# A change to a kernel

A Trainium2 kernel in Tile. Each change is traced through the code before it is run; then its result is given, and at the end why.

## The inputs

From the reference program:

~~~python
D_MODEL = 2048
BATCH = 1
SEQ = 512
DEPTH = 1
CTX_LEN = 256
GRID_W = 64
HEAD_DIM = 128
ATT_W = (3 * D_MODEL) // 4
N_Q_HEADS = ATT_W // HEAD_DIM
N_KV_HEADS = 4
Q_PER_KV = N_Q_HEADS // N_KV_HEADS
KV_W = N_KV_HEADS * HEAD_DIM
FNET_W = D_MODEL // 4
N_FNET_GROUPS = 4
FNET_GROUP = FNET_W // N_FNET_GROUPS
ROPE_THETA = 10000.0
ROPE_AXIS_DIM = HEAD_DIM // 2
ROPE_NFREQ = ROPE_AXIS_DIM // 2
Q_BLOCK = 128
EPS = 1e-6
OFF_Q = 0
OFF_K = OFF_Q + ATT_W
OFF_V = OFF_K + KV_W
OFF_ZA = OFF_V + KV_W
OFF_UB = OFF_ZA + ATT_W
OFF_ZB = OFF_UB + FNET_W
OFF_GA = OFF_ZB + FNET_W
OFF_GB = OFF_GA + D_MODEL
IN_W = OFF_GB + D_MODEL
R_ZA = 0
R_UB = OFF_UB - OFF_ZA
R_ZB = OFF_ZB - OFF_ZA
R_GA = OFF_GA - OFF_ZA
R_GB = OFF_GB - OFF_ZA
kernel_name = "hybrid_gqa_fnet_gated_dit_block"
_drawn_inputs = setup_inputs
def setup_inputs(seed: int = 0) -> dict:
    key = jax.random.key(seed)
    ks = jax.random.split(key, 16)
    f32 = jnp.float32
    nrm = lambda k, shape, s: jax.random.normal(k, shape, f32) * s
    return {
        "x": nrm(ks[0], (BATCH, SEQ, D_MODEL), 1.0),
        "c": nrm(ks[1], (BATCH, D_MODEL), 1.0),
        "ctx": nrm(ks[2], (BATCH, CTX_LEN, D_MODEL), 1.0),
        "c_ctx": nrm(ks[3], (D_MODEL,), 1.0),
        "w_ada": nrm(ks[4], (DEPTH, D_MODEL, 3 * D_MODEL), D_MODEL ** -0.5),
        "b_ada": nrm(ks[5], (DEPTH, 3 * D_MODEL), 0.01),
        "norm_g": 1.0 + nrm(ks[6], (DEPTH, D_MODEL), 0.01),
        "w_in": nrm(ks[7], (DEPTH, D_MODEL, IN_W), D_MODEL ** -0.5),
        "q_norm_g": 1.0 + nrm(ks[8], (DEPTH, HEAD_DIM), 0.01),
        "k_norm_g": 1.0 + nrm(ks[9], (DEPTH, HEAD_DIM), 0.01),
        "w_proj_a": nrm(ks[10], (DEPTH, ATT_W, D_MODEL), ATT_W ** -0.5),
        "w_proj_b": nrm(ks[11], (DEPTH, FNET_W, D_MODEL), FNET_W ** -0.5),
        "w_out": nrm(ks[12], (DEPTH, D_MODEL, D_MODEL), D_MODEL ** -0.5),
        "final_g": 1.0 + nrm(ks[13], (D_MODEL,), 0.01),
    }
def setup_inputs(seed=0):
    import zlib
    import numpy as np
    out = dict(_drawn_inputs(seed))
    spreads = {}
    factors = {'ctx': 5.043,
     'b_ada': 8.0,
     'norm_g': 8.0,
     'q_norm_g': 8.0,
     'k_norm_g': 8.0,
     'final_g': 5.567}
    for name, (base, spread) in spreads.items():
        noise = np.random.default_rng([zlib.crc32(name.encode()), seed]).standard_normal(out[name].shape)
        drawn = base * np.exp(spread * noise) if base else spread * noise
        out[name] = __import__('jax').numpy.asarray(drawn.astype(out[name].dtype))
    for name, factor in factors.items():
        out[name] = (out[name] * factor).astype(out[name].dtype)
    return out
~~~

## The kernel

This version passes the check below. Parts that the changes do not touch are left out, as marked.

~~~python
from contextlib import ExitStack
import numpy as np
import concourse.bass as bass
import concourse.tile as tile
from concourse import mybir
from concourse._compat import with_exitstack
from concourse.masks import make_identity
F32 = mybir.dt.float32
F32R = mybir.dt.float32r
ACT = mybir.ActivationFunctionType
ALU = mybir.AluOpType
AX = mybir.AxisListType
PSUM = bass.MemoryType.PSUM
DRAM = bass.MemoryType.DRAM
P = 128
D = 2048
T = 512
C = 256
KK = D // P
HD = 128
NH = 12
# ... lines 22 to 30 left out
NS = len(START)
GROUPS = [(0, 1), (1, 1), (2, 2), (4, 4), (8, 4), (12, 4)]
RAW = 4
HL, MORE_HL = 3, 2
FORMS = ("Z5", "S2", "S3", "S4")
# ... lines 36 to 42 left out
NQZ, NGATE = 3, 4
CHUNKS = (0, 2, 1, 3)
LOADED = {"P1": ("Z5",), "P2": ("S2", "S3")}
BRANCH_A, BRANCH_B = (0, 1, 2, 3, 4, 5), (6, 7)
# ... lines 47 to 50 left out
def start_pieces():
    off, r = 0, []
    for kb, nk in GROUPS:
        per = 8 // nk
        new = [(kb, nk, t, min(per, NS - t)) for t in range(0, NS, per)]
        if kb == 0:
            new = [(0, 1, 0, 2), (0, 1, 2, 6)]
# ... lines 58 to 64 left out
def block_kernel(ctx, tc, xT, ctxT, x, c_row, w_ss, w_gate, vecs, qkg, rope, dft_c, dft_s,
# ... lines 66 to 68 left out
    def region(name, side="left", **kw):
        st = ExitStack()
        return st, st.enter_context(tc.tile_pool(name=name, bufs=1, side=side, **kw))
    const = sb("const")
    hm = sb("hm", KK)
    wp = sb("wp")
    bst, bpool = region("bpool", "right")
    rc = bpool.tile([P, C], F32, name="rc")
    dsc = ctx.enter_context(tc.tile_pool(name="dsc", bufs=1, space=DRAM))
    gs = dsc.tile([KK, P], F32, name="gs")
# ... lines 79 to 82 left out
    f_d = dsc.tile([4, P, 8, 256], F32, name="f_d")
# ... lines 84 to 86 left out
    def uid(s):
        cnt[0] += 1
        return f"{s}{cnt[0]}"
    turns = {}
    def slot(pool, shape, dt=F32):
        n = turns[pool] = turns.get(pool, -1) + 1
        return pool.tile([P] + list(shape), dt, tag=f"s{n % KK}", bufs=1, name=uid("s"))
# ... lines 94 to 96 left out
        return ps.tile(list(shape), F32, tag="b1", bufs=4, name=uid("pb"))
# ... lines 98 to 101 left out
        return nc.vector.tensor_tensor(lo, src, hi.bitcast(F32), op=ALU.subtract)
    todo, ahead = [], []
    chain, left = [], [0] * 4
    raw_pools, hl_pools = [(wp, RAW, "raw", RAW)], [wp] * HL
    class Piece:
        def __init__(self, key, parts, cols, n, kind="wp", stage=None, pc=0, nxt=None, dst=None, off=False):
# ... lines 108 to 112 left out
    def start_load():
# ... lines 114 to 120 left out
        free = [p for p in raw_pools for _ in range(p[1] - used.count(p))]
# ... lines 122 to 124 left out
        for p, src in zip(free, e.parts):
            raw = p[0].tile([P, 1024], F32, tag=p[2], bufs=p[3], name=uid("wr"))[:, : e.cols]
# ... lines 127 to 133 left out
    def load_more():
        while todo and len(ahead) < 8 and start_load():
            pass
# ... lines 137 to 149 left out
    def split_piece(e):
        if e.out is not None or e.kind == "raw":
            return
        raws = [r for _, r in e.raws]
# ... lines 154 to 158 left out
        hi, lo = e.dst() if e.dst else hl_tiles()
# ... lines 160 to 162 left out
        else:
            hi, lo = hi[:, : e.cols], lo[:, : e.cols]
# ... lines 165 to 171 left out
    def get(key):
        load_more()
        turn = [e for e in ahead if not e.aside]
        assert turn[0].key == key, (turn[0].key, key)
        for e in turn[: len(hl_pools)]:
            split_piece(e)
        load_more()
        e = turn[0]
        ahead.remove(e)
        free.extend(p[0::2] for p, _ in e.raws if p in retired)
        return e.raws[0][1] if e.kind == "raw" else e.out
# ... lines 183 to 188 left out
    free, retired, home = [], [], {}
    def slot_tile(p, shape, dt):
        return p[0].tile([P] + list(shape), dt, tag=p[1], bufs=1, name=uid("s"))
    def take(shape, dt=F32, pool=None):
        p = next((p for p in free if p[0] is pool), free[0])
        free.remove(p)
        t = slot_tile(p, shape, dt)
        home[id(t)] = p, t
        return t
    def give(*ts):
        free.extend(home.pop(id(t))[0] for t in ts)
    def mm3(o, ah, al, bh, bl, start, stop, cont=False):
        nc.tensor.matmul(o, ah, bh, start=start, stop=False, skip_group_check=cont)
        nc.tensor.matmul(o, ah, bl, start=False, stop=False, skip_group_check=cont)
        nc.tensor.matmul(o, al, bh, start=False, stop=stop, skip_group_check=cont)
# ... lines 204 to 211 left out
    small = const.tile([P, 6 * KK], F32, name="small")
    nc.sync.dma_start(small, vecs)
    cvt, bada, ng = small[:, : 2 * KK], small[:, 2 * KK : 5 * KK], small[:, 5 * KK :]
    bsc1 = const.tile([P, KK], F32, name="bsc1")
    nc.vector.tensor_scalar(bsc1, bada[:, KK : 2 * KK], 1.0, None, op0=ALU.add)
    shift = const.tile([P, KK, 2], F32, name="shift")
    gain = const.tile([P, KK, 2], F32, name="gain")
    gcol = const.tile([P, KK], F32, name="gcol")
    gparts = const.tile([P, 2 * KK], F32, name="gparts")
    pairs = []
    hhi = [None] * KK
    hlo = [None] * KK
    for p in start_pieces():
        stream(("start", p), w_start[p[0] : p[0] + P * p[1]].rearrange("(p c) -> p c", p=P), p[1], p[2 + 1])
    for q in range(2):
        stream(("dfts", q), dft_s[:, q], 1024, 2, "raw")
    stream(("dftc", 0), dft_c, 256, 1, "raw")
    for w, half in ((0, 0), (0, 1), (1, 1)):
        for pc in range(8):
            stream(("kv", w, half, pc), w_kv[w, pc], 1024, 2)
    s_tiles = []
    whole = {}
    def load_form(f, h, q=None):
        if (f, h) not in whole:
            return False
        i = FORM_ROWS.index(f)
        (q or nc.sync).dma_start(whole[f, h], f_d[i, :, 4 * h : 4 * h + 4, :])
# ... lines 239 to 245 stand in the diff
        what = next(p[2] for p in PRODUCTS if p[0] == name)
        for pc in range(4):
            key = (name, g, pc)
            part = lambda i: w[CHAIN[i][0], CHAIN[i][1], pc]
            if isinstance(what, tuple):
                off = name == "P7"
                stream(key, [w[a, b, pc] for a, b in what], 1024, 2, pc=pc, nxt=part(3) if off else None, off=off)
            else:
                stream(key, [part(what)] if what in by_dve else [], 1024, 2, stage=what, pc=pc,
                       nxt=part(what + 1) if what < 2 and what + 1 not in by_dve else None)
                todo[-1].first = part(0)
    flat = lambda v: v.rearrange("p t c -> p (t c)")
    def stream_keys(g):
        stream(("K", g), k_d[g], NKEY, 1, dst=lambda: tiles(g))
        stream(("V", g), flat(v_d[g]), NKEY, KT, dst=lambda: tiles(g))
    DONE = {"P2": (0, 0), "P7": (1, 1), "Q3": (0, 1), "Q4": (1, 0)}
    for g in range(NQZ + NGATE):
        for name in ONE_GROUP:
            if (g, name) == (NQZ + NGATE - 1, "Q4"):
# ... lines 265 to 268 left out
    for i in range(2):
        stream(("b", i), flat(b_d[i]), 1024, 2, dst=lambda: tiles("b"))
    for n, j in enumerate(CHUNKS):
        for pc in BRANCH_B:
            stream(("pab", j, pc), w_pab[j, pc], 1024, 2)
        if n + 1 < NKV:
            stream_keys(n + 1)
    S = {}
    for n, j in enumerate(CHUNKS):
        for pc in BRANCH_A:
            stream(("pab", j, pc), w_pab[j, pc], 1024, 2)
    for name in OUT_GROUP:
        stream_product(name, 8, w_o[1], BY_DVE_OUT)
        if name in DONE:
            half, c = DONE[name]
            stream(("x", half, 2 + c), flat(x[half, 2 + c]), 1024, 1, "raw")
    for name in ONE_GROUP:
        stream_product(name, 9, w_o[0], BY_DVE_OUT)
        half, c = {"P2": (0, 0), "P7": (1, 1), "Q3": (1, 0)}.get(name, (0, 0))
# ... lines 288 to 310 left out
    nc.scalar.activation(ce, cvt, ACT.Exp, scale=-1.0)
# ... lines 312 to 318 left out
        acc = bank2()
# ... lines 320 to 337 left out
        acc = bank2()[:, :T]
# ... lines 339 to 354 left out
        acc = bank()
# ... lines 356 to 362 left out
    def make_h(hi, lo, src, rr, kb, j, pool, n):
        tmp = pool.tile([P, n], F32, tag="htmp", bufs=2, name=uid("ht"))
        first = nc.vector.scalar_tensor_tensor(tmp, src, gain[:, kb, j : j + 1], rr, op0=ALU.mult, op1=ALU.mult)
        nc.scalar.activation(hi, tmp, ACT.Identity, bias=shift[:, kb, j : j + 1])
# ... lines 367 to 377 left out
    def columns(acc, kb):
# ... lines 379 to 381 left out
        for i in range(2):
            turned = nc.tensor.transpose(sp[:, P * i : P * i + P], o[:, P * i : P * i + P], ident)
# ... lines 384 to 391 left out
        for _ in range(n):
            nc.tensor.matmul(wacc[:, :256], ones, src, start=True, stop=True)
    def start_work():
# ... lines 395 to 402 left out
        for p in start_pieces():
            kb, nk, t, nt = p[2:]
            wh, wl = get(("start", p))
            if t >= 0:
                for i in range(nt):
                    acc = bank()
                    c = slice(P * i, P * i + P)
                    for k in range(nk):
                        mm3(acc, wh[:, k, c], wl[:, k, c], hhi[kb + k], hlo[kb + k], k == 0, k == nk - 1)
                    keep(pt(t + i), acc, kb == 0)
                    yield 3 * nk
            else:
                if kb in begins:
                    vacc = [bank() for _ in range(4)]
                for i in range(4):
                    c = slice(P * i, P * i + P)
                    for k in range(nk):
                        mm3(vacc[i], hhi[kb + k][:, c], hlo[kb + k][:, c], wh[:, k, :], wl[:, k, :],
# ... lines 421 to 423 left out
                    yield 3 * nk
    def modulation(kb):
        acc = bank2()
        matvec(acc, [wada.pop((kb, h), None) or wada_load(kb, h) for h in range(2)])
        sp = columns(acc, kb)
        nc.vector.tensor_scalar(shift[:, kb, :], sp[:, 0, :], bada[:, kb : kb + 1], None, op0=ALU.add)
        nc.vector.tensor_scalar(gain[:, kb, :], sp[:, 1, :], bsc1[:, kb : kb + 1], ng[:, kb : kb + 1],
                                op0=ALU.add, op1=ALU.mult)
# ... lines 432 to 436 left out
    def form_row(j):
        f = pap.tile([P, 4, 256], F32, tag="f4", bufs=1, name=uid("f4"))
        v = pap.tile([P, 2, 256], F32, tag="f2", bufs=1, name=uid("f2"))
        for kb, t in ((j, f[:, 0:2, :]), (j + 8, v)):
            nc.vector.tensor_tensor(t, *(w[kb].bitcast(F32).rearrange("p (i c) -> p i c", i=2) for w in (hhi, hlo)),
                                    op=ALU.add)
        s3, z5, s2, s4 = (f[:, i, :] for i in range(4))
        nc.vector.tensor_tensor(s3, s3, z5, op=ALU.subtract)
# ... lines 445 to 451 stand in the diff
        if kb:
            modulation(kb)
        if kb % 2 == 0:
            pairs.append([hm_tile([P, 2, T], F32R, name=uid(n)) for n in ("hh", "hl")])
        hhi[kb], hlo[kb] = (t[:, kb % 2, :] for t in pairs[-1])
        ins = make_h(hhi[kb], hlo[kb], xt[:, kb, :], rx if kb else rx0[0], kb, 0, pap, T)
        if kb == 0:
            nc.scalar.copy(rx, rx0[0])
            split_piece(ahead[0])
            with tc.issue_after(ins[1].ins):
                for e in ahead[1:3]:
                    split_piece(e)
        full = max([k + n for k, n in GROUPS if k + n <= kb] or [0])
        owed = 36 * full
# ... lines 466 to 475 stand in the diff
    for t in range(4):
        nc.gpsimd.dma_start(v_d[:, :, t, :].rearrange("g p d -> p g d"), vals[:, t, :].rearrange("p (g d) -> p g d", g=4))
    hX, lX = (lambda k: hhi[k]), (lambda k: hlo[k])
    fn, fnp = region("fn")
    uh = fnp.tile([P, 4, T], F32R, name="uh")
    ul = fnp.tile([P, 4, T], F32R, name="ul")
    fch = fnp.tile([P, 2, 256], F32R, name="fch")
    fsq = fnp.tile([P, 2, 2, 2, T], F32R, name="fsq")
    def halves(g):
        u2 = fnp.tile([P, T], F32, tag="u2", bufs=2, name=uid("u2"))
        nc.vector.tensor_tensor(u2[:, :256], part[:, g, :256], part[:, g, 256:], op=ALU.add)
# ... lines 487 to 489 left out
    for q in range(2):
        split_from(get(("dfts", q)).rearrange("p (m n) -> p m n", m=2), fsq[:, 0, q], fsq[:, 1, q])
    raw = get(("dftc", 0))
    split_from(raw, fch[:, 0, :], fch[:, 1, :])
# ... lines 494 to 496 left out
    def channels(g):
        ah = fnp.tile([P, 4, 256], F32R, tag="ah", bufs=2, name=uid("ah"))
        al = fnp.tile([P, 4, 256], F32R, tag="al", bufs=2, name=uid("al"))
        for m2 in range(2):
            acc = bank()
            for i in range(2):
                mt = 2 * m2 + i
                s = slice(mt * P, (mt + 1) * P)
                mm3(acc[:, 256 * i : 256 * i + 256], uh[:, g, s], ul[:, g, s], fch[:, 0, :], fch[:, 1, :], True, True)
            split_from(acc.rearrange("p (i n) -> p i n", i=2), ah[:, 2 * m2 : 2 * m2 + 2, :], al[:, 2 * m2 : 2 * m2 + 2, :])
        AH[g] = ah, al
    def positions(g):
        ah, al = AH.pop(g)
        acc = bank()
        for e in range(2):
            o = acc[:, 256 * e : 256 * e + 256]
            n = slice(256 * e, 256 * e + 256)
            for a in range(2):
                c = slice(128 * a, 128 * a + 128)
                for r in range(2):
                    mm3(o, ah[:, 2 * e + r, c], al[:, 2 * e + r, c], fsq[:, 0, a, r, n], fsq[:, 1, a, r, n],
                        a == 0 and r == 0, a == 1 and r == 1)
        alt = lambda v: v.rearrange("p (s e) -> p e s", e=2)
        nc.vector.scalar_tensor_tensor(alt(bb[:, g, :]), acc.rearrange("p (e s) -> p e s", e=2), 1.0 / 256.0,
                                       alt(part[:, 4 + g, :]), op0=ALU.mult, op1=ALU.mult)
    crs, crp = region("cr", "right")
    def ct_load(q):
        ct = crp.tile([P, 2, C], F32, tag="ct", bufs=2, name=uid("ct"))
        nc.sync.dma_start(ct, ctxT[:, q : q + 2, :])
        return ct[:, 0, :], ct[:, 1, :]
    def gate_b(g):
        z = part[:, 4 + g, :]
        e = fnp.tile([P, T], F32, tag="sil", bufs=2, name=uid("e"))
        nc.scalar.activation(e, z, ACT.Sigmoid)
        nc.vector.tensor_tensor(z, z, e, op=ALU.mult)
# ... lines 532 to 537 left out
            channels(g + 2)
    squares(ct_load, C, rc, lambda: crp.tile([P, C], F32, tag="sq", bufs=4, name=uid("sq")),
            crp.tile([P, C], F32, name="run"))
    crs.close()
    fn.close()
    for i in range(2):
        nc.gpsimd.dma_start(b_d[i], bb[:, 2 * i : 2 * i + 2, :])
    pst.close()
# ... lines 546 to 552 stand in the diff
    kr, krp = region("kr", "right")
    ropek = krp.tile([P, 2, 4, HD], F32, name="ropek")
    gt = krp.tile([P, 2, HD], F32, name="gt")
    nc.scalar.dma_start(ropek, rope)
    nc.scalar.dma_start(gt, qkg[:, 2:4, :])
    for a in range(2):
        nc.vector.tensor_tensor(ropek[:, a], ropek[:, a], gt[:, None, a, :].broadcast_to([P, 4, HD]), op=ALU.mult)
    def context_rows(kb):
        ct = cpp.tile([P, 2, C], F32, tag="ct", bufs=2, name=uid("ct"))
# ... lines 562 to 564 left out
    def head_rstd(src, pool):
        sq = pool.tile([P, 4, HD], F32, tag="sq", bufs=1, name=uid("sq"))
        nc.scalar.activation(sq, src, ACT.Square)
        ss = pool.tile([P, 4], F32, tag="ss", bufs=2, name=uid("ss"))
        nc.vector.tensor_reduce(ss, sq, axis=AX.X, op=ALU.add)
        nc.gpsimd.tensor_scalar(ss, ss, 1.0 / HD, EPS, op0=ALU.mult, op1=ALU.add)
        nc.gpsimd.tensor_tensor(ss, ss, mhalf[:, 0:4], op=ALU.pow)
        return ss
    def key_rows(acc, t):
        rr = head_rstd(acc, krp)
        kn = krp.tile([P, 4, HD], F32, tag="kn", bufs=1, name=uid("kn"))
        if t < 4:
            cosb = ropek[:, 0, t, None, :].broadcast_to([P, 4, HD])
            nc.vector.tensor_tensor(kn, acc, cosb, op=ALU.mult)
            t2 = krp.tile([P, 4, HD], F32, tag="sq", bufs=1, name=uid("t2"))
            r5 = lambda v: v.rearrange("p h (a f j) -> p h a f j", a=2, f=2)
            for f in range(2):
                sinb = ropek[:, 1, t, None, :].broadcast_to([P, 4, HD])
                nc.vector.tensor_tensor(r5(t2)[:, :, :, f, :], r5(acc)[:, :, :, 1 - f, :],
                                        r5(sinb)[:, :, :, f, :], op=ALU.mult)
            nc.vector.tensor_tensor(kn, kn, t2, op=ALU.add)
        else:
            nc.vector.tensor_tensor(kn, acc, gt[:, None, 0, :].broadcast_to([P, 4, HD]), op=ALU.mult)
        nc.vector.tensor_tensor(kn, kn, rr[:, :, None].broadcast_to([P, 4, HD]), op=ALU.mult)
        return kn
    def key_turn(kn, t):
        s = slice(t * P, (t + 1) * P)
        tp = bank()
        for h in range(4):
            nc.tensor.transpose(tp[:, h * P : (h + 1) * P], kn[:, h, :], ident)
        kt = krp.tile([P, 4, P], F32, tag="kt", bufs=2, name=uid("kt"))
        nc.scalar.copy(kt, tp.rearrange("p (h d) -> p h d", h=4))
        nc.gpsimd.dma_start(k_d[:, :, s].rearrange("g p s -> p g s"), kt)
    keys, kn = [], None
    for which, half in ((0, 0), (0, 1), (1, 1)):
        toks = range(3 * half, 3 * half + 3) if which == 0 else (4, 5)
        b = bank2()
        accs = [b[:, :512], b[:, 512:], bank()]
        for pc in range(8):
            wh, wl = get(("kv", which, half, pc))
            if half == 0:
                context_rows(2 * pc)
            for k in range(2):
                kk = 2 * pc + k
                for a, t in zip(accs, toks):
                    s = slice(t * P, (t + 1) * P) if t < 4 else slice((t - 4) * P, (t - 3) * P)
                    xh, xl = (hhi[kk][:, s], hlo[kk][:, s]) if t < 4 else (hch[:, kk, s], hcl[:, kk, s])
                    mm3(a, xh, xl, wh[:, k, :], wl[:, k, :], kk == 0, kk == KK - 1)
            if keys and pc in (1, 3, 5):
                a, t = keys.pop(0)
# ... lines 615 to 617 left out
        for a, t in zip(accs, toks):
            a = a.rearrange("p (h d) -> p h d", h=4)
            if which == 1:
                vt = krp.tile([P, 4, P], F32, tag="kt", bufs=2, name=uid("vt"))
                nc.scalar.copy(vt, a)
                nc.gpsimd.dma_start(v_d[:, :, t, :].rearrange("g p d -> p g d"), vt)
            else:
                keys.append((a, t))
        if keys:
            kn = key_rows(*keys[0])
    kr.close()
# ... lines 629 to 647 stand in the diff
    jobs = []
    def job():
        if jobs:
            jobs.pop(0)()
    class Banks:
        def __init__(self):
            self.b = [pair("y") for _ in range(2)]
        def __getitem__(self, i):
            return self.b[i[1]][i[0], 0, i[2]]
    class Group:
        def __init__(self, g, forms, new, done, tags, last=None):
            self.g, self.forms, self.new, self.done, self.tags, self.last = g, forms, new, done, tags, last
            self.acc, self.V = {}, None
        def mm(self, a, form, j, t, w, start, stop, cont=False):
            s = slice(t * P, (t + 1) * P)
            ah, al = self.forms[form][j]
            mm3(a[:, t, :], ah[:, s], al[:, s], w[0][:, j % 2, :], w[1][:, j % 2, :],
                start, stop, cont)
        def run(self, name):
            form, which = next((f, c) for n, f, _, c in PRODUCTS if n == name)
            start = which not in self.acc
            if start:
                self.acc[which] = Banks() if self.last and which == "c" else pair(self.tags[which])
            a = self.acc[which]
            if name == "Q4" and self.last:
                return self.finish(a, form)
            for pc in range(4):
                w = get((name, self.g, pc))
# ... lines 676 to 679 left out
                for f, h in between(self.g, name, pc):
                    self.forms[f][4 * h : 4 * h + 4] = split_form(whole.pop((f, h)), fm)
                job()
            sub = lambda o, x, y: nc.vector.tensor_tensor(o, x, y, op=ALU.subtract)
            if name == "P1":
                self.X = self.new()
                nc.scalar.copy(self.X, a)
            elif name == "Q5":
                self.Y = self.new()
                nc.scalar.copy(self.Y, a)
            elif name == "P2":
                self.done(0, 0, a, None)
            elif name == "Q6":
                self.V = self.new()
                sub(self.V, a, self.X)
                sub(self.Y, self.V, self.Y)
            elif name == "P7" and self.last:
# ... lines 697 to 699 left out
            elif name == "P7":
                sub(self.V, self.V, a)
                self.done(1, 1, self.V, self.V)
            elif name == "Q3":
                if not self.last:
                    sub(self.X, a, self.X)
                self.done(0, 1, a if self.last else self.X, self.X)
            elif name == "Q4":
                sub(self.Y, a, self.Y)
                self.done(1, 0, self.Y, self.Y)
        def finish(self, a, form):
            w = []
            for t in range(2):
                for j in range(8):
                    if len(w) <= j // 2:
                        w.append(get(("Q4", self.g, j // 2)))
                        job()
                        job()
                    self.mm(a, form, j, t, w[j // 2], False, j == 7, cont=True)
                self.last(self.Y, a, t)
    def gate_done(half, c, v, t):
        t = new_ev() if t is None else t
# ... lines 722 to 732 stand in the diff
    def rotations():
        gq = new_q()[:, 0, 0:2, :]
        nc.scalar.dma_start(ropeq, rope)
        nc.scalar.dma_start(gq, qkg[:, 0:2, :])
        for a in range(2):
            nc.vector.scalar_tensor_tensor(ropeq[:, a], ropeq[:, a], HD ** -0.5,
                                           gq[:, None, a, :].broadcast_to([P, 4, HD]), op0=ALU.mult, op1=ALU.mult)
    sums = shift.rearrange("p k j -> p (k j)")
    stats = gain.rearrange("p k j -> p (k j)")
    def qz_done(half, c, v, t):
        if c:
            e = pair("x" if half else "y")
            nc.scalar.activation(e, v, ACT.Tanh, scale=0.5)
            nc.vector.scalar_tensor_tensor(v, e, 1.0, v, op0=ALU.add, op1=ALU.mult)
            r = v.rearrange("p t (h d) -> p t h d", h=4)
        else:
            v = v.rearrange("p t (h d) -> p t h d", h=4)
            r, t2 = new_q(), pair("y").rearrange("p t (h d) -> p t h d", h=4)
            ss = sums[:, 8 * half : 8 * half + 8]
            r5 = lambda w: w.rearrange("p h (a f j) -> p h a f j", a=2, f=2)
            for b in range(2):
                cosb, sinb = (ropeq[:, i, 2 * half + b, None, :].broadcast_to([P, 4, HD]) for i in range(2))
                for h in range(4):
                    nc.scalar.activation(t2[:, b, h, :], v[:, b, h, :], ACT.Square,
                                         accum_out=ss[:, 4 * b + h : 4 * b + h + 1])
                nc.vector.tensor_tensor(r[:, b], v[:, b], cosb, op=ALU.mult)
                for f in range(2):
                    nc.vector.tensor_tensor(r5(t2[:, b])[:, :, :, f, :], r5(v[:, b])[:, :, :, 1 - f, :],
                                            r5(sinb)[:, :, :, f, :], op=ALU.mult)
            nc.gpsimd.tensor_scalar(ss, ss, 1.0 / HD, EPS, op0=ALU.mult, op1=ALU.add)
            nc.gpsimd.tensor_tensor(ss, ss, mhalf[:, 0:8], op=ALU.pow)
            nc.vector.tensor_tensor(r, r, t2, op=ALU.add)
            nc.vector.tensor_tensor(r, r, ss.rearrange("p (t h) -> p t h", t=2)[:, :, :, None].broadcast_to([P, 2, 4, HD]),
                                    op=ALU.mult)
# ... lines 767 to 794 stand in the diff
        nc.gpsimd.dma_start(qz[h], qz_d[h])
    def get_keys(g):
        kv[g] = get(("K", g)) + get(("V", g))
    def turn_queries(h, tq):
        for t in range(4):
            nc.tensor.transpose(tq[:, t * P : (t + 1) * P], qz[h][:, 0, t, :], ident)
        qs[h] = take((2, T), F32R)
        split_from(tq, qs[h][:, 0, :], qs[h][:, 1, :])
    LAST = NQZ + NGATE - 1
    for g in range(NQZ + NGATE):
# ... lines 805 to 816 stand in the diff
                whole["S4", 1] = new_ev().rearrange("p t (j c) -> p (t j) c", j=2)
                for h in range(2):
                    load_form("S4", h, nc.gpsimd)
            if (g, name) == (0, "Q5"):
# ... lines 821 to 846 stand in the diff
        for i in range(2):
            hi, lo = get(("b", i))
            bsl += [(hi[:, n, :], lo[:, n, :]) for n in range(2)]
        for n, j in enumerate(CHUNKS):
            w = [get(("pab", j, pc)) for pc in BRANCH_B]
            for t in range(4):
# ... lines 853 to 859 stand in the diff
                    mm3(acc, hi[:, s], lo[:, s], w[k // 2][0][:, k % 2, :], w[k // 2][1][:, k % 2, :], k == 0, k == 3)
                    if k < 3:
                        yield
                nc.scalar.copy(y[:, t % 2, :], acc)
                yield
        give(*kept.pop("b"))
    fl = filler()
    def fill(n):
        for _ in range(n):
            next(fl, None)
    probs, pts, branch = {}, {}, {}
    NSTEP = 4 * NH
    def scores(i):
        h, t = divmod(i, 4)
# ... lines 874 to 880 stand in the diff
        nc.vector.tensor_reduce(mx[:, 0:1], sc[:, :NKEY], axis=AX.X, op=ALU.max, negate=True)
        probs[i] = take((NKEY,))
        nc.scalar.activation(probs[i], sc[:, :NKEY], ACT.Exp, bias=mx[:, 0:1], accum_out=mx[:, 1:2])
        nc.vector.reciprocal(mx[:, 2:3], mx[:, 1:2])
        z = qz[h][:, 1, t, :]
        nc.scalar.mul(z, z, mx[:, 2:3])
        if t == 3:
# ... lines 888 to 894 stand in the diff
            pts[i // 2] = [atp.tile([P, KT, 256], F32R, tag=n, bufs=2, name=uid(n)) for n in ("pth", "ptl")]
        c = slice((i % 2) * P, (i % 2) * P + P)
        split_from(tp[:, :NKEY].rearrange("p (k q) -> p k q", k=KT), *(w[:, :, c] for w in pts[i // 2]))
        give(p)
    def values(half):
        h, second = divmod(half, 2)
        vh, vl = kv[h // GQ][2:]
        pth, ptl = pts.pop(half)
        av = b1()
        for k in range(KT):
            mm3(av[:, :256], vh[:, k, :], vl[:, k, :], pth[:, k, :], ptl[:, k, :], k == 0, k == KT - 1)
        for t in range(2):
            nc.tensor.transpose(av[:, 256 + t * P : 256 + (t + 1) * P], qz[h][:, 1, 2 * second + t, :], ident)
        if not second:
            branch[h] = take((2, T))
        at, zt = (branch[h][:, i, 256 * second : 256 * second + 256] for i in range(2))
        nc.scalar.copy(zt, av[:, 256:])
        nc.vector.scalar_tensor_tensor(at, av[:, :256], 0.5, zt, op0=ALU.mult, op1=ALU.mult)
        if second:
            if h % 2 == 0:
                S[h // 2] = [take((2, T), F32R) for _ in range(2)]
            split_from(branch[h][:, 0, :], *(w[:, h % 2, :] for w in S[h // 2]))
# ... lines 917 to 932 stand in the diff
        if i % 2 == 1 and i >= 3:
# ... lines 934 to 954 stand in the diff
        tp = pair(tag)
        for b in range(2):
            for t in range(4):
                c = slice((2 * i + b) * P, (2 * i + b + 1) * P)
                nc.tensor.transpose(tp[:, b, t * P : (t + 1) * P], merged[j, t // 2][:, t % 2, c], ident)
        if i == 0:
            raws[j] = [take((4, 256)) for _ in range(2)]
        else:
            give(*(merged[j, h] for h in range(2) if id(merged[j, h]) in home))
        for h in range(2):
            nc.scalar.copy(raws[j][h][:, 2 * i : 2 * i + 2, :], tp[:, :, 256 * h : 256 * h + 256])
    def form(name, h):
        (a11, a21), (a12, a22) = raws[h], raws.get(h + 2, (None, None))
# ... lines 968 to 970 left out
        elif name == "Z5":
            nc.vector.tensor_tensor(a21, a21, a22, op=ALU.subtract)
            dead = [a21]
        elif name == "S2":
            nc.vector.tensor_tensor(a11, a11, a22, op=ALU.add)
        elif name == "S4":
            nc.vector.tensor_tensor(a12, a12, a11, op=ALU.subtract)
            dead = [a11, a12]
        elif name == "A22":
            dead = [a22]
        src = {"A11": a11, "S3": a11, "S2": a11, "Z5": a21, "A12": a12, "S4": a12, "A22": a22}[name]
        hi, lo = take((4, 256), F32R), take((4, 256), F32R)
        split_from(src, hi, lo)
        mf[name][4 * h : 4 * h + 4] = rows4(hi, lo)
        held[name, h] = hi, lo
        give(*dead)
    def form_job(name, h):
        return lambda: form(name, h)
    extra = [p[:1] + (1,) + p[1:] + (1,) for p in free[:3]]
    del free[:3]
    raw_pools += extra
    for n, j in enumerate(CHUNKS):
        if n == 3:
            retired += extra
            for p in extra:
                raw_pools.remove(p)
                if not any(q == p for e in ahead for q, _ in e.raws):
# ... lines 998 to 1025 stand in the diff
            jobs.extend(form_job(f, 1) for f in ("Z5", "S2", "S4", "A22"))
        else:
            jobs[:] = turned + jobs
            jobs.extend(form_job(f, j % 2) for f in (("A11", "S3"), ("A12", "Z5", "S2", "S4", "A22"))[j // 2])
    give(*(t for pc in BRANCH_A for t in S[pc]))
    o, gates, fgs = {}, {}, {}
    def load_rows(g):
        for l, src in ((gates, gs.rearrange("(o k) p -> o (k p)", o=1)), (fgs, final_g)):
            l[g] = take((2, 512))
            nc.scalar.dma_start(l[g], src[:, 1024 * g : 1024 * g + 1024].broadcast_to([P, 1024]))
    row = lambda l, j: l[j // 2][:, j % 2, None, :].broadcast_to([P, 2, 512])
    ssq = const.tile([P, 4, 5], F32, name="ssq")
    nc.vector.memset(ssq, 0.0)
    new_o = lambda: take((2, 512))
    squared = take((1024,))
    def squares_of(v, t, i):
        nc.scalar.activation(squared[:, : v.shape[-1]], v, ACT.Square, accum_out=ssq[:, t, i : i + 1])
    def finish_chunk(half, j):
# ... lines 1044 to 1046 left out
        nc.vector.tensor_tensor(t, t, row(fgs, j), op=ALU.mult)
    def prepare(t, half, j):
        o[half, j] = t
        nc.vector.tensor_tensor(t, t, row(gates, j), op=ALU.mult)
        nc.vector.tensor_tensor(t, get_x(half, j), t, op=ALU.subtract)
    def out_done(half, j, v, t):
        if (half, j) == (0, 1):
            tmp = new_o()
            nc.vector.tensor_tensor(tmp, v, row(gates, j), op=ALU.mult)
            nc.vector.tensor_tensor(t, t, tmp, op=ALU.add)
            for i in range(2):
                squares_of(t[:, i, :], i, j)
            for i in range(2):
                scale_early(i)
            return
        t = new_o() if t is None else t
        nc.vector.tensor_tensor(t, v, row(gates, j), op=ALU.mult)
        o[half, j] = t
        nc.vector.tensor_tensor(t, t, get_x(half, j), op=ALU.add)
        jobs.extend([lambda: finish_chunk(half, j)])
# ... lines 1067 to 1087 left out
    class Rms:
        def __init__(self, t):
            self.t, self.r = t, const.tile([P, 2], F32, tag="r", bufs=4, name=uid("r"))
        def add(self):
# ... lines 1092 to 1096 left out
        def scale(self, j, act=False):
# ... lines 1098 to 1105 left out
    def last(Y, a, t):
        while jobs:
            job()
        tmp = new_o()[:, 0, :]
        half = [(slice(0, 256), 0), (slice(256, 512), 4)]
        def weigh(c):
            nc.vector.tensor_tensor(tmp[:, c], a[:, t, c], gates[0][:, 0, c], op=ALU.mult)
        def add(c, i):
            nc.vector.tensor_tensor(Y[:, t, c], tmp[:, c], Y[:, t, c], op=ALU.add)
            squares_of(Y[:, t, c], 2 + t, i)
        if t == 0:
            for c, i in half:
                weigh(c)
                add(c, i)
            return
        with tc.manual_schedule(engines={mybir.EngineType.DVE, mybir.EngineType.Activation}):
            r2, r3 = Rms(2), Rms(3)
            for c, _ in half:
                weigh(c)
            r2.add()
            r2.root()
            for c, i in half:
                add(c, i)
            r2.turn()
            r2.scale(1)
            r2.scale(2)
            r2.scale(3, True)
            r3.add()
            r3.root()
            r2.scale(0)
            r3.turn()
            r3.scale(3, True)
            r3.scale(1)
            r3.scale(2, True)
            r3.scale(0)
    def free_form(name):
        for h in range(2):
# ... lines 1143 to 1152 stand in the diff
            prepare(last_group.X, 0, 1)
        elif name == "Q4":
            prepare(last_group.Y, 1, 0)
        last_group.run(name)
        free_form(next(f for n, f, _, _ in PRODUCTS if n == name))
        if name == "P1":
            load_rows(0)
    while jobs:
        job()
# ... lines 1162 to 1177 left out
def _layout(x, c, ctx, c_ctx, w_ada, b_ada, norm_g, w_in, q_norm_g, k_norm_g, w_proj_a, w_proj_b, w_out, final_g):
    A = lambda v: np.ascontiguousarray(v)
    x, ctx, w_ada, w_in = (np.asarray(v)[0] for v in (x, ctx, w_ada, w_in))
    w_pa, w_pb, w_o = (np.asarray(v)[0] for v in (w_proj_a, w_proj_b, w_out))
    col = lambda v: np.asarray(v).reshape(KK, P).T
    rope, dft_c, dft_s = _constants()
    d = {}
    d["xT"] = A(x.T.reshape(KK, P, T).transpose(1, 0, 2))
    d["ctxT"] = A(ctx.T.reshape(KK, P, C).transpose(1, 0, 2))
    wk = w_ada.reshape(KK, P, 3, KK, P)
    d["w_ss"] = A(wk[:, :, :2].transpose(3, 1, 0, 2, 4).reshape(KK, P, KK, 2 * P))
    d["w_gate"] = A(w_ada[:, 2 * D :].reshape(2, 1024, KK, P).transpose(0, 2, 3, 1).reshape(2 * KK, P, 1024))
    d["c_row"] = A(np.asarray(c))
# ... lines 1191 to 1228 left out
~~~

## The check

Each version is built for the chip and then run in the instruction-level simulator with its race detector on. The run must end, and the outputs must be finite and agree with the reference within bounds. A version can fail by a data race, a semaphore race, a deadlock, NaN or inf, wrong values, a read of memory that it has not written, or a refusal by the build. The simulator fills memory that was never written with NaN and refuses most reads of bytes that still belong to an earlier tile. Tile gives a tile its slot at its first write; tiles of one tag take their slots in the order in which the code first writes them, while other ready work may be reordered; a deadlock over slots is found when the kernel is built.

## Change 1, to the kernel above

~~~diff
--- before.py
+++ after.py
@@ -239,7 +239,7 @@
         return True
     kept = {}
     def tiles(key):
-        new = [take((1024,), F32R, fm) for _ in range(2)]
+        new = [take((1024,), F32R) for _ in range(2)]
         kept.setdefault(key, []).extend(new)
         return new
     def stream_product(name, g, w, by_dve):
@@ -445,7 +445,11 @@
         nc.vector.tensor_tensor(z5, z5, v[:, 1, :], op=ALU.subtract)
         nc.vector.tensor_tensor(s2, s3, v[:, 1, :], op=ALU.add)
         nc.vector.tensor_tensor(s4, v[:, 0, :], s2, op=ALU.subtract)
-        nc.gpsimd.dma_start(f_d[:, :, j, :].rearrange("f p c -> p f c"), f)
+        made.append((j, f))
+    made = []
+    def keep_row():
+        j, f = made.pop()
+        nc.scalar.dma_start(f_d[:, :, j, :].rearrange("f p c -> p f c"), f)
     work = start_work()
     done = 0
     for kb in range(KK):
@@ -466,10 +470,14 @@
         lim = min(owed, done + 48)
         while done < lim:
             done += next(work)
+        if kb > 10:
+            keep_row()
         if kb >= 10:
             form_row(kb - 10)
-    form_row(6)
-    form_row(7)
+    for j in (6, 7):
+        keep_row()
+        form_row(j)
+    keep_row()
     pa.close()
     for _ in work:
         pass
@@ -546,7 +554,12 @@
     bbst.close()
     rp = ctx.enter_context(tc.tile_pool(name="rp", bufs=1, reuse_waits="tile"))
     chain += [rp.tile([P, 1024], F32, name=f"R{pc}") for pc in range(4)]
-    raw_pools.append((rp, 2, "raw", 2))
+    raw_pools += [(rp, 1, f"raw{i}", 1) for i in range(2)]
+    fm = ctx.enter_context(tc.tile_pool(name="fm", bufs=1, reuse_waits="tile"))
+    for i, f in enumerate(FORMS):
+        for h in range(2):
+            if (i, h) < (3, 1):
+                whole[f, h] = slot(fm, (4, 256))
     cp, cpp = region("cp", "right")
     hch = cpp.tile([P, KK, C], F32R, name="hch")
     hcl = cpp.tile([P, KK, C], F32R, name="hcl")
@@ -629,19 +642,29 @@
     cp.close()
     bst.close()
     pss.close()
-    fm = ctx.enter_context(tc.tile_pool(name="fm", bufs=1, reuse_waits="tile"))
+    fm2 = ctx.enter_context(tc.tile_pool(name="fm2", bufs=1, reuse_waits="tile"))
+    fms = [fm2 if i >= 7 else p for i, p in enumerate([fm] * KK)]
+    turn_fm = [7]
     evs, evp = region("evp", "right", reuse_waits="tile")
     new_ev = lambda: evp.tile([P, 2, 512], F32, tag="ev", bufs=4, name=uid("ev"))
     qzs, qzp = region("qzp", "right", reuse_waits="tile")
-    psg, psp = region("psg", None, space=PSUM, reuse_waits="tile")
-    psum = [psp]
+    psp = ctx.enter_context(tc.tile_pool(name="psp", bufs=1, space=PSUM, reuse_waits="tile"))
+    last_y = [0]
     rows4 = lambda hi, lo: [(hi[:, j, :], lo[:, j, :]) for j in range(4)]
     def split_form(src, pool):
-        hi, lo = slot(pool, (4, 256), F32R), slot(pool, (4, 256), F32R)
+        pair_of = []
+        for _ in range(2):
+            i = turn_fm[0] % KK
+            turn_fm[0] += 1
+            pair_of.append(slot_tile((fms[i], f"s{i}"), (4, 256), F32R))
+        hi, lo = pair_of
         split_from(src, hi, lo)
         return rows4(hi, lo)
     def pair(tag):
-        return psum[-1].tile([P, 2, 512], F32, tag=tag, bufs=2, name=uid(tag))
+        if tag == "y":
+            last_y[0] += 1
+            return psp.tile([P, 2, 512], F32, tag=f"y{last_y[0] % 2}", bufs=1, name=uid(tag))
+        return psp.tile([P, 2, 512], F32, tag=tag, bufs=2, name=uid(tag))
     forms = {"A11": [(hhi[j][:, :256], hlo[j][:, :256]) for j in range(8)],
              "A12": [(hhi[j + 8][:, :256], hlo[j + 8][:, :256]) for j in range(8)],
              "A22": [(hhi[j + 8][:, 256:], hlo[j + 8][:, 256:]) for j in range(8)]}
@@ -722,11 +745,8 @@
         g = group.g - NQZ
         nc.scalar.activation(t, v, ACT.Sigmoid)
         nc.scalar.dma_start(g_d[g // 2, half, 2 * (g % 2) + c], t.rearrange("p t c -> p (t c)"))
-    for i, f in enumerate(FORMS):
+    for f in FORMS:
         forms[f] = [None] * 8
-        for h in range(2):
-            if (i, h) < (3, 1):
-                whole[f, h] = slot(fm, (4, 256))
     ropeq = qzp.tile([P, 2, 4, HD], F32, name="ropeq")
     def new_q():
         return qzp.tile([P, 2, 4, HD], F32, tag="q", bufs=1, name=uid("q"))
@@ -767,28 +787,21 @@
         for b in range(2):
             nc.scalar.dma_start(qz_d[4 * group.g : 4 * group.g + 4, :, c, 2 * half + b, :].rearrange("h p d -> p h d"),
                                 r[:, b])
-    crow = None
-    def silu_of_row(half):
-        row = gvp.tile([P, 1024], F32, tag="crow", bufs=1, name=uid("crow"))
-        nc.scalar.dma_start(row, c_row[:, 1024 * half : 1024 * half + 1024].broadcast_to([P, 1024]))
-        e = flat(new_ev())
-        nc.scalar.activation(e, row, ACT.Tanh, scale=0.5)
-        nc.vector.scalar_tensor_tensor(row, e, 1.0, row, op0=ALU.add, op1=ALU.mult)
-        return row
+    crow = [None]
+    def load_row(half):
+        crow[0] = rp.tile([P, 1024], F32, tag="raw1", bufs=1, name=uid("crow"))
+        nc.scalar.dma_start(crow[0], c_row[:, 1024 * half : 1024 * half + 1024].broadcast_to([P, 1024]))
+    def silu_of_row():
+        e = take((1024,))
+        nc.scalar.activation(e, crow[0], ACT.Tanh, scale=0.5)
+        nc.vector.scalar_tensor_tensor(crow[0], e, 1.0, crow[0], op0=ALU.add, op1=ALU.mult)
+        give(e)
     def ask_gate(q):
         todo.insert(0, Piece(("gate", q), [w_gate[q]], 1024, 1, "raw"))
         todo[0].aside = True
     def use_gate(q):
-        if not any(e.key == ("gate", q) for e in ahead):
-            jobs.insert(0, lambda: use_gate(q))
-            return
         w = get_aside(("gate", q))
-        nc.vector.scalar_tensor_tensor(w, w, 0.5, crow, op0=ALU.mult, op1=ALU.mult, accum_out=gparts[:, q : q + 1])
-    def finish_jobs():
-        for _ in range(16):
-            load_more()
-            job()
-        assert not jobs
+        nc.vector.scalar_tensor_tensor(w, w, 0.5, crow[0], op0=ALU.mult, op1=ALU.mult, accum_out=gparts[:, q : q + 1])
     qz, qs, kv = {}, {}, {}
     def load_head(h):
         qz[h] = take((2, 4, HD))
@@ -805,12 +818,7 @@
         if g == NQZ:
             qzs.close()
             gvs, gvp = region("gvp", "right", reuse_waits="tile")
-            raw_pools.append((gvp, 1, "raw", 1))
-        if g in (NQZ, NQZ + 2):
-            finish_jobs()
-            crow = silu_of_row((g - NQZ) // 2)
-            for q in range(8 * (g - NQZ), 8 * (g - NQZ) + KK):
-                jobs += [lambda q=q: ask_gate(q), lambda: None, lambda q=q: use_gate(q)]
+            raw_pools.append((gvp, 2, "raw", 2))
         group = Group(g, forms, new_ev, qz_done if g < NQZ else gate_done, {"a": "x", "b": "y", "c": "x"})
         for name in ONE_GROUP:
             if g == 0 and name == "P2":
@@ -821,26 +829,26 @@
                 hl_pools += range(MORE_HL)
                 rotations()
             elif (g, name) == (LAST, "Q3"):
-                finish_jobs()
-                raw_pools.pop()
-                free += [(fm, f"s{i % KK}") for i in range(7, 7 + KK)]
+                free += [(fms[i % KK], f"s{i % KK}") for i in range(7, 7 + KK)]
                 for h in range(2):
                     load_head(h)
             elif (g, name) == (LAST, "Q4"):
                 hl_pools[:] = [p for p in hl_pools if not isinstance(p, int)]
+                raw_pools.pop()
+                raw_pools.remove((rp, 1, "raw1", 1))
+                load_row(0)
                 get_keys(0)
                 jobs.append(lambda: turn_queries(0, pair("y")[:, 0, :]))
             group.run(name)
-    nc.vector.tensor_tensor(gcol, gparts[:, :KK], gparts[:, KK:], op=ALU.add)
-    nc.vector.tensor_tensor(gcol, gcol, bada[:, 2 * KK :], op=ALU.add)
-    nc.gpsimd.dma_start(gs.rearrange("k p -> p k"), gcol)
     gvs.close()
     evs.close()
-    psg.close()
     free += [(hm, f"s{(9 + i) % KK}") for i in range(KK)]
     ats_, atp = region("atp", "right", reuse_waits="tile")
-    psa_, psa = region("psa", None, space=PSUM, reuse_waits="tile")
-    b1 = lambda: psa.tile([P, 512], F32, tag="b1", bufs=1, name=uid("pb"))
+    turned_y = last_y[0] % 2
+    last_y[0] += 1
+    both = pair("y")
+    fill_acc, b1 = both[:, 0, :], lambda: both[:, 1, :]
+    silu_of_row()
     ybs, S = {}, {}
     def filler():
         bsl = []
@@ -853,7 +861,7 @@
                 if t % 2 == 0:
                     y = chain[2 * n + t // 2].rearrange("p (t c) -> p t c", t=2) if n < 2 else take((2, 512))
                     ybs[j, t // 2] = y
-                acc = psa.tile([P, 512], F32, tag="acc", bufs=1, name=uid("pf"))
+                acc = fill_acc
                 s = slice(t * P, t * P + P)
                 for k in range(4):
                     hi, lo = bsl[k]
@@ -874,7 +882,7 @@
         kh, kl = (k[:, 0, :] for k in kv[h // GQ][:2])
         s = slice(t * P, (t + 1) * P)
         qh, ql = qs[h][:, 0, s], qs[h][:, 1, s]
-        sc = psa.tile([P, 1024], F32, tag="sc", bufs=2, name=uid("sc"))
+        sc = flat(pair("x"))
         for a, b in ((0, 512), (512, 768)):
             mm3(sc[:, a:b], qh, ql, kh[:, a:b], kl[:, a:b], True, True)
         mx = stats[:, 4 * (i % 4) : 4 * (i % 4) + 4]
@@ -888,7 +896,7 @@
             give(qs.pop(h))
     def turn(i):
         p = probs.pop(i)
-        tp = psa.tile([P, 1024], F32, tag="tp", bufs=1, name=uid("tp"))
+        tp = flat(psp.tile([P, 2, 512], F32, tag=f"y{turned_y}", bufs=1, name=uid("tp")))
         for k in range(KT):
             nc.tensor.transpose(tp[:, k * P : (k + 1) * P], p[:, k * P : (k + 1) * P], ident)
         if i % 2 == 0:
@@ -917,16 +925,28 @@
             give(branch.pop(h), qz.pop(h))
             if h % GQ == GQ - 1:
                 give(*kept.pop(h // GQ))
+    def products(j, accs):
+        for pc in BRANCH_A:
+            wh, wl = get(("pab", j, pc))
+            sh, sl = S[pc]
+            for t in range(4):
+                s = slice(t * P, (t + 1) * P)
+                for k in range(2):
+                    mm3(accs[t // 2][:, t % 2, :], sh[:, k, s], sl[:, k, s], wh[:, k, :], wl[:, k, :],
+                        pc == 0 and k == 0, pc == BRANCH_A[-1] and k == 1)
+                yield pc, t
     filled = 0
     for i in range(NSTEP + 2):
         h, t = divmod(i, 4)
         if i < NSTEP:
             if t == 2 and h + 2 < NH:
                 load_head(h + 2)
+            if i % 3 == 0:
+                ask_gate(i // 3)
             if i % 12 == 8 and i // 12 + 1 < NKV:
                 get_keys(i // 12 + 1)
             scores(i)
-        want = 60 * (i + 1) // NSTEP if i < NSTEP else 64
+        want = min(3 + 61 * (i + 1) // NSTEP, 64)
         if want > filled:
             fill(1)
             filled += 1
@@ -934,21 +954,30 @@
             values((i - 3) // 2)
         if 1 <= i <= NSTEP:
             turn(i - 1)
+        if i % 3 == 0 and i:
+            use_gate(i // 3 - 1)
         if t == 2 and h + 1 < NH:
             turn_queries(h + 1, b1())
         if want > filled:
             fill(want - filled)
             filled = want
-    fill(1)
+        if i == NSTEP - 1:
+            fill(1)
+            first_sums = [pair("x") for _ in range(2)]
+            first = products(CHUNKS[0], first_sums)
+        if i >= NSTEP - 1:
+            next(first)
+            next(first)
+    load_row(1)
+    silu_of_row()
     ats_.close()
-    psa_.close()
-    psum.append(ctx.enter_context(tc.tile_pool(name="psm", bufs=1, space=PSUM, reuse_waits="tile")))
     gp = ctx.enter_context(tc.tile_pool(name="gp", bufs=1, side="right", reuse_waits="tile"))
     free += [(gp, f"s{i}") for i in range(6)]
     def load_gate(which, half, j):
         t = take((2, 512), pool=gp)
         nc.gpsimd.dma_start(t, g_d[which, half, j].rearrange("p (t c) -> p t c", t=2))
         return t
+    m = -1
     raws, merged, mf, comb = {}, {}, {n: [None] * 8 for n in ("A11", "A12", "A22") + FORMS}, {}
     held = {}
     def turn_merged(j, i, tag):
@@ -998,28 +1027,33 @@
                     free.append(p[0::2])
         gb = [load_gate(1, h, j) for h in range(2)]
         ga = [load_gate(0, h, j) for h in range(2)]
-        accs = [pair("yx"[n % 2]) for _ in range(2)]
-        for pc in BRANCH_A:
-            wh, wl = get(("pab", j, pc))
-            sh, sl = S[pc]
-            for t in range(4):
-                s = slice(t * P, (t + 1) * P)
-                for k in range(2):
-                    mm3(accs[t // 2][:, t % 2, :], sh[:, k, s], sl[:, k, s], wh[:, k, :], wl[:, k, :],
-                        pc == 0 and k == 0, pc == BRANCH_A[-1] and k == 1)
+        accs = [pair("xy"[n % 2]) for _ in range(2)] if n else first_sums
+        for pc, t in products(j, accs) if n else first:
+            if t < 3:
+                continue
             if pc:
                 job()
-            if pc in (2, 3):
-                y = ybs[j, pc - 2]
-                nc.vector.tensor_tensor(y, gb[pc - 2], y, op=ALU.mult)
-                give(gb[pc - 2])
-                gb[pc - 2] = y
+            if pc > 3:
+                y = ybs[j, pc - 4]
+                nc.vector.tensor_tensor(y, gb[pc - 4], y, op=ALU.mult)
+                give(gb[pc - 4])
+                gb[pc - 4] = y
+            m += 1
+            if 3 <= m < 19:
+                use_gate(KK + m - 3)
+            if m < 16:
+                ask_gate(KK + m)
+            if m == 19:
+                nc.vector.tensor_tensor(gcol, gparts[:, :KK], gparts[:, KK:], op=ALU.add)
+                nc.vector.tensor_tensor(gcol, gcol, bada[:, 2 * KK :], op=ALU.add)
+                nc.gpsimd.dma_start(gs.rearrange("k p -> p k"), gcol)
+                raw_pools.append((rp, 1, "raw1", 1))
         for h in range(2):
             nc.vector.tensor_tensor(ga[h], accs[h], ga[h], op=ALU.mult)
             nc.vector.tensor_tensor(gb[h], ga[h], gb[h], op=ALU.add)
             merged[j, h] = gb[h]
         give(*ga)
-        turned = [lambda j=j, i=i, n=n: turn_merged(j, i, "yx"[n % 2]) for i in range(2)]
+        turned = [lambda j=j, i=i, n=n: turn_merged(j, i, "xy"[n % 2]) for i in range(2)]
         if n == 3:
             waiting = jobs[:]
             jobs[:] = [lambda: load_rows(1), lambda: None] + turned + [form_job("A12", 1)] + waiting
@@ -1143,10 +1177,10 @@
             give(*held.pop((name, h)))
     more = (free.pop(0), free.pop(0))
     hl_pools.append(more)
-    out_group = Group(8, mf, new_o, lambda half, c, v, t: out_done(half, 2 + c, v, t), {"a": "y", "b": "x", "c": "y"})
+    out_group = Group(8, mf, new_o, lambda half, c, v, t: out_done(half, 2 + c, v, t), {"a": "x", "b": "y", "c": "x"})
     for name in OUT_GROUP:
         out_group.run(name)
-    last_group = Group(9, mf, new_o, out_done, {"a": "y", "b": "x", "c": "y"}, last)
+    last_group = Group(9, mf, new_o, out_done, {"a": "x", "b": "y", "c": "x"}, last)
     for name in ONE_GROUP:
         if name == "Q3":
             nc.scalar.activation(mhalf[:, 8:9], ssq[:, 0, 2:3], ACT.Sqrt)
~~~

### Trace

1. The diff, hunk by hunk.
- `tiles` takes from any free slot.
- `form_row` defers its store to `keep_row`, on the scalar queue.
- `rp` raw slots become `raw0` and `raw1`. `fm` opens early with seven `whole` tiles.
- `fm2` holds s7 to s15. One PSUM pool `psp` serves to the end: tag x has 2 slots, y is split into `y0` and `y1` by `last_y`.
- Gate rows: `crow` moves to `raw1`; `ask_gate`/`use_gate` move into attention and the merge.
- Attention PSUM: `both` (banks for `fill_acc` and `b1`), `tp` on the other y, `sc` on x.
- `products` generator, `first_sums`, m counter, later `ybs` use.
- Tags swap: chunks "xy", output groups a:x, b:y, c:x.

2. Form rows. kb=10 runs `form_row(0)`; kb=11 stores row 0, then forms row 1; kb=15 stores row 4 and forms row 5; the tail stores 5, forms 6, stores 6, forms 7, stores 7. `made` never holds two entries, and f4 (bufs=1) is stored before its next tile. `hhi[j + 8]` at kb is index kb-2, already made.

3. Form slots. `(i, h) < (3, 1)` gives 7 tiles, s0 to s6 of `fm`. `turn_fm` starts at 7, so splits use s7..s15 in `fm2`, then s0..s6: 16 tiles. Z5 has been split before s0 returns for S3. The later `free += ... range(7, 7 + KK)` names the same 16 slots.

4. Space. Slots are 4 KiB; `fm`+`fm2` is 28+36 = 64, as before; `gvp` has two raws instead of raw+crow, 8 either way. In the context phase `fm` adds 28 KiB: hm 64, wp about 40, rp 24, fm 28, cp about 38, kr about 13, rc 1, near 208 plus const. The passing q phase sums, the same way, to hm 64+wp 40+rp 24+fm 64+evp 16+qzp 8 = 216 plus const, so the new peak is below one that builds. No refusal follows.

5. PSUM size. x is 2 tiles of 2 banks, y0 and y1 2 banks each: 8 banks.

6. Attention PSUM. `turned_y` is the parity before the increment, `both` takes the other parity, so `tp` never shares a slot with `both`. Is `fill_acc` disturbed by `b1`? Each half is 512 fp32, one full bank; the Trainium skill's page on PSUM limits the zero region to the bank written. In `values`, the sums on `av[:, :256]` stop before the transposes enter that bank. `sc` uses x with two slots, and `first_sums` is created after `scores(47)`.

7. Fill order against the stream. `want` at i is 3+61(i+1)//48. `get_keys(1)` at i=8 finds filled=3+10=13, between 1 and 16; at i=20, 28, within 17 to 32; at i=32, 43, within 33 to 48. The filler has 4*4*4=64 yields; `fill(1)` at i=47 is the 65th and ends it before `first` asks for a BRANCH_A piece. Stream order holds.

8. Generator `first`. i=47, 48 and 49 take two steps each: pc 0 for t=0..3, then pc 1 for t=0,1. The merge resumes at pc=1, t=2. So chunk 0 gives m=0..4, then 5..10, 11..16, 17..22. Asks at m<16 cover q 16..31, uses at 3<=m<19 the same; m==19 writes `gcol` and `gs` in the last chunk, before `load_rows(1)`. In attention asks i=0..45 cover 0..15 and uses i=3..48 follow. `load_row(1)` comes after use 15. The body of `get_aside` is left out, and with it whether it loads more or returns retired slots; no verdict rests on it.

9. `load_row(0)` takes `raw1` while an earlier piece may still sit there. Pieces ahead then are K, V, Q4 and perhaps b; all are split by the end of Q4, because the last Q4 `get` splits the first three. Nothing before `silu_of_row` reads crow, so the row can wait.

10. Merge tags. n=0 and 2 use x, n=1 and 3 use y; the turns of chunk n use chunk n's tag while chunk n+1 accumulates on the other. After n=3 on y, the out group starts its a on x. This closes for the ordinary groups.

11. The last group. `run` has `Banks() if self.last and which == "c" else pair(self.tags[which])`, and `Banks` still has `[pair("y") for _ in range(2)]`. Before, b was on x and c's Banks took both y slots. Now b is "y". Is b live when Banks is first written?

12. What b holds. `P1` leaves X = P1. Q6 does `sub(self.V, a, self.X)` then `sub(self.Y, self.V, self.Y)` with Y a copy taken at Q5, so that accumulator holds Q5+Q6. Outside the last group Q3 gives `sub(self.X, a, self.X)`. In this seven-product scheme the (0,1) block needs Q5, Q6 and Q3 together, and X carries only P1, so a at Q3 must be the same accumulator, live from Q5 to Q3. Q4 in `finish` passes start False, so c began earlier, with P7.

13. Order. The `PRODUCTS` and `ONE_GROUP` lines are left out. The printed order is P2, P7, Q3, Q4 in `DONE` and P2, P7, Q3 in the last group's x loads, and all four derived forms are given free at Q3, so P7, which uses one, appears to come first. Then at P7, b holds one of y0/y1, and Banks writes t=0 into one and t=1 into the other. Three live tiles meet two slots.

14. Can Q3 overtake? P7's weights stay in their hi/lo slots until both t halves are multiplied. P7 and Q3 need four pieces each from few hi/lo sets (three in `wp` plus `more`), first written in code order, so Q3's pieces queue behind P7's. P7 waits for b's release, b waits for Q3, and Q3 waits for P7's weights: a cycle over slots, seen at the build.

15. Weighing. The remaining changes trace cleanly. The swap of tags without `Banks` is certain to block if P7 precedes Q3; were Q3 earlier, b would be released and the version would run. Riskiest otherwise is `get_aside`. The forecast is a deadlock over the y slots in the last group.

Verdict before the run: it deadlocks (chance of passing: 27 in 100).

### Result

The version deadlocked.

~~~text
DeadlockException: Deadlock detected!
Tile s1092_7435 (needed by I-7436, InstDMACopy from kernel.py::808) is waiting for a slot of tag 's9' of pool 'fm2' (bufs=1); all of that tag's slots are held by s951_6515.
Tile crow1289_8811 (needed by I-8812, InstDMACopy from kernel.py::793) is waiting for a slot of tag 'raw1' of pool 'rp' (bufs=1); all of that tag's slots are held by crow960_6584.
Tile wr1107_7530 (needed by I-7531, InstDMACopy from kernel.py::127) is waiting for a slot of tag 'raw0' of pool 'rp' (bufs=1); all of that tag's slots are held by wr1032_7011.
Tile tp992_6740 (needed by I-6741, InstMatmult from kernel.py::901) is waiting for a slot of tag 'y1' of pool 'psp' (bufs=1); all of that tag's slots are held by y975_6674.
Tile s1043_7092 (needed by I-7093, InstDMACopy from kernel.py::808) is waiting for a slot of tag 's10' of pool 'hm' (bufs=1); all of that tag's slots are held by s991_6733.
Tile whi1033_7013 (needed by I-7015, InstActivation from kernel.py::101) is waiting for a slot of tag 'hi' of pool 'wp' (bufs=3); all of that tag's slots are held by whi1030_7007, whi979_6690, whi982_6696.
Tile s1055_7148 (needed by I-7150, InstActivation from kernel.py::101) is waiting for a slot of tag 's0' of pool 'hm' (bufs=1); all of that tag's slots are held by s1007_6846.
Tile wr1127_7662 (needed by I-7663, InstDMACopy from kernel.py::127) is waiting for a slot of tag 'raw' of pool 'wp' (bufs=4); all of that tag's slots are held by wr1029_7005, wr1051_7140, wr1054_7146, wr1104_7524.
If the tiles on a line above must be live at the same time, raise bufs= for their tag or give some of them another tag.
  line 1259, in kernel: with tile.TileContext(nc) as tc:
~~~

## Trying a fix

The line for `tp992_6740` says that it waits for `y1`, which `y975_6674` holds. `turned_y = last_y[0] % 2` records a parity p. The change then runs `last_y[0] += 1`, and `pair("y")` adds one again, so `both` gets p + 2: the same tag as `tp`. `both` stays live through attention for `fill_acc` and `b1`, while every `turn` needs `tp`. Most other lines are attention or merge work behind it. A repair can give `both` the other parity; dropping the extra increment does that and keeps the two-way split. The same over-booking of y stands in `Banks`: two y tiles while the last group's b, now on y, likely still lives. The swap of tags calls for x there, where a is done after `P2`.

~~~diff
--- before.py
+++ after.py
@@ -675,5 +675,5 @@
     class Banks:
         def __init__(self):
-            self.b = [pair("y") for _ in range(2)]
+            self.b = [pair("x") for _ in range(2)]
         def __getitem__(self, i):
             return self.b[i[1]][i[0], 0, i[2]]
@@ -846,5 +846,4 @@
     ats_, atp = region("atp", "right", reuse_waits="tile")
     turned_y = last_y[0] % 2
-    last_y[0] += 1
     both = pair("y")
     fill_acc, b1 = both[:, 0, :], lambda: both[:, 1, :]
~~~

With one increment `both` takes p + 1, last held by the final gate group's b, and `tp` takes p, freed once the first queries are copied. The next y pair starts on p again, so chunk 1 and the turns alternate cleanly. The last group then holds one y and two x pairs, within four. The risk is a left-out line that takes an x pair beside `Banks`, or a hidden cycle over raw slots for the gate rows. A pass is likelier than not. Chance of passing: 72 in 100.

The patched version passed the check.

The pass confirms that one parity step in front of `both` removes the stall; the patched version was not run on a chip. The hunk that drops `last_y[0] += 1`, the second of the patch, cures the fault and adds no order. `fill_acc` and `b1` keep their two banks and `tp` its own tag, so no part of the change is given up. The `Banks` hunk, the first of the patch, rests on a guess at the left-out `PRODUCTS` and `ONE_GROUP` lines and was not run alone, so it is not proven. No other printed place calls for mending.

## Why change 1 failed

A tag with `bufs=1` has one slot, so a tile that stays in use through a loop cannot share it with a tile that the loop writes in between when the two must be live at the same time. The rule comes from the code and the message. Before the change `tp`, `acc` and `b1` had tags of their own in `psa`, so no counter decided whether they shared a slot.

On a chip. The build stops while the instructions are being ordered, so no program exists and nothing reaches a chip.

The trace in hindsight. The forecast of a deadlock was right, but by a wrong cause: the trace blamed `Banks` in the last group, while the printed stall is in attention. Step 6 is where it was missed. Its claim "`both` takes the other parity" is false, because `pair` increments again, and so is "`tp` never shares a slot with `both`". Step 1 already makes the same false claim in "`tp` on the other y". Step 15's "The remaining changes trace cleanly" falls with it, and so does "the version would run" for an earlier Q3, since the attention stall stands in either order.

The 64 yields, the `filled` values 13, 28 and 43, the m ranges of step 8 and the eight banks of step 5 recount correctly. Steps 12 to 14 rest on the left-out `PRODUCTS` and `ONE_GROUP` lines. Their doubt about `Banks` is unsettled: no line of the message names it, and the patched version has `pair("x")` there, so its pass does not show whether `pair("y")` would have blocked.

To carry over. When a change picks a tag by a counter that the allocating helper also advances, run the counter by hand through every increment, the helper's included, before accepting that two tiles in use at the same time have different single-slot tags.
